# A change to a kernel

A Trainium2 kernel in Tile. Each change is traced through the code before it is run; then its result is given, and at the end why.

## The inputs

From the reference program:

~~~python
D_MODEL = 1024
BATCH = 1
SEQ = 1024
DEPTH = 1
N_META = 16
LEAD = 128
PAD = LEAD - N_META
EPS = 1e-6
GLA_HEADS = 4
GLA_DK = D_MODEL // 2
GLA_DV = D_MODEL
GLA_HK = GLA_DK // GLA_HEADS
GLA_HV = GLA_DV // GLA_HEADS
GLA_RANK = 16
GLA_NORMALIZER = 16.0
GLA_CHUNK = 64
SWA_HQ = 16
SWA_HKV = 2
SWA_HD = 64
SWA_GRP = SWA_HQ // SWA_HKV
SWA_WINDOW = 128
SWA_BLOCK = 128
SSD_DINNER = 2 * D_MODEL
SSD_HEADDIM = 64
SSD_HEADS = SSD_DINNER // SSD_HEADDIM
SSD_GROUPS = 4
SSD_HPG = SSD_HEADS // SSD_GROUPS
SSD_DSTATE = 128
SSD_CONV = 4
SSD_CHUNK = 128
SSD_XBC = SSD_DINNER + 2 * SSD_GROUPS * SSD_DSTATE
N_BRANCH = 3
D_FF = 4 * D_MODEL
IN_SIZES = (GLA_DK, GLA_DK, GLA_DV, GLA_DV, GLA_RANK,
            SWA_HQ * SWA_HD, SWA_HKV * SWA_HD, SWA_HKV * SWA_HD,
            SSD_DINNER, SSD_XBC, SSD_HEADS,
            N_BRANCH * D_MODEL)
N_IN = sum(IN_SIZES)
kernel_name = "hybrid_gla_swa_ssd_gated_merge"
_first_inputs = setup_inputs
~~~

The reference program's inputs, by name, type and shape:

~~~text
x: float32 [1, 1024, 1024]
meta_tokens: float32 [16, 1024]
norm_mix: float32 [1, 1024]
w_in: float32 [1, 1024, 12592]
b_gate: float32 [1, 3072]
gla_w_gate_up: float32 [1, 16, 512]
gla_b_gate_up: float32 [1, 512]
gla_norm: float32 [1, 256]
swa_sinks: float32 [1, 16]
ssd_conv_w: float32 [1, 4, 3072]
ssd_conv_b: float32 [1, 3072]
ssd_dt_bias: float32 [1, 32]
ssd_A_log: float32 [1, 32]
ssd_D: float32 [1, 32]
ssd_norm: float32 [1, 2048]
w_branch_gla: float32 [1, 1024, 1024]
w_branch_swa: float32 [1, 1024, 1024]
w_branch_ssd: float32 [1, 2048, 1024]
w_out: float32 [1, 1024, 1024]
norm_mlp: float32 [1, 1024]
w_mlp_in: float32 [1, 1024, 4096]
w_mlp_out: float32 [1, 4096, 1024]
final_norm: float32 [1024]
~~~

## The kernel

This version passes the check below. Parts that the changes do not touch are left out, as marked.

~~~python
from contextlib import ExitStack
import concourse.bass as bass
import concourse.tile as tile
from concourse import mybir
from concourse.masks import make_identity
from concourse._compat import with_exitstack
F32 = mybir.dt.float32
F32R = mybir.dt.float32r
U32 = mybir.dt.uint32
AF = mybir.ActivationFunctionType
ALU = mybir.AluOpType
PSUM = bass.MemoryType.PSUM
DRAM = bass.MemoryType.DRAM
P = 128
D = 1024
KD = D // P
SEQ = 1024
NM = 16
T = NM + SEQ
NT = SEQ // P
EPS = 1e-6
GQ, GK, GV, GR, GLR = 0, 512, 1024, 2048, 3072
SQ, SK, SV = 3088, 4112, 4240
MZ, MX, MDT, GATE = 4368, 6416, 9488, 9520
MB, MC = MX + 2048, MX + 2560
PIECES = ((0, 346), (346, 346), (692, 348))
CONV_PIECES = ((0, 346), (342, 350), (688, 352))
HALVES = ((NM, 512), (NM + 512, 512))
NEG = -1e38
ZA = 2
FG, FS, FE, FA = (1, 1, 1, 0), (1, 0, 1, 1), (1, 1, 1, 1), (0, 1)
HP = 600
def up(ap, axis, shape):
    return ap.unsqueeze(axis).broadcast_to(shape)
@with_exitstack
def hybrid_layer_kernel(ctx, tc, x, meta_tokens, norm_mix, w_in, b_gate, gla_w_gate_up, gla_b_gate_up,
                        gla_norm, swa_sinks, ssd_conv_w, ssd_conv_b, ssd_dt_bias, ssd_A_log, ssd_D, ssd_norm,
                        w_branch_gla, w_branch_swa, w_branch_ssd, w_out, norm_mlp, w_mlp_in, w_mlp_out,
                        final_norm, out):
    nc = tc.nc
    sub, add, mult, amax, amin = ALU.subtract, ALU.add, ALU.mult, ALU.max, ALU.min
    x2d = x[0]
    w_in2 = w_in[0]
    w_in_v = w_in2.rearrange("(k p) c -> p k c", p=P)
    out2d = out[0]
    const = ctx.enter_context(tc.tile_pool(name="const", bufs=1))
    wp = ctx.enter_context(tc.tile_pool(name="wp", bufs=2))
    dram = ctx.enter_context(tc.tile_pool(name="dram", bufs=1, space=DRAM))
    p1 = ctx.enter_context(ExitStack())
    acc = p1.enter_context(tc.tile_pool(name="acc", bufs=3, space=PSUM))
    sm = ctx.enter_context(tc.tile_pool(name="sm", bufs=4))
    def acc_tile():
        return acc.tile([P, 512], F32, tag="acc", name="acc_ps")
    def bank(pool, tag, bufs):
        return pool.tile([P, 512], F32, tag=tag, name=f"ps_{tag}", bufs=bufs)
    def bank_pool(name):
        return tc.tile_pool(name=name, bufs=1, space=PSUM, reuse_waits="tile")
    ident = const.tile([P, P], F32, name="ident")
    make_identity(nc, ident)
    mhalf = const.tile([P, 8], F32, name="mhalf")
    nc.gpsimd.memset(mhalf, -0.5)
    causal = const.tile([P, P], F32, name="causal")
    nc.gpsimd.memset(causal, 1.0)
    nc.gpsimd.affine_select(out=causal, in_=causal, pattern=[[1, P]], compare_op=ALU.is_ge, fill=0.0,
                            base=0, channel_multiplier=-1)
    causal_u = causal.bitcast(U32)
    def rstd_of(ss, n, name, rows=P, cols=1):
        ms = sm.tile([P, 8], F32, tag="ms", name="ms")
        nc.vector.tensor_scalar(ms[:rows, :cols], ss, 1.0 / n, EPS, op0=mult, op1=add)
        rs = sm.tile([P, 8], F32, tag="rs", name=name)
        nc.gpsimd.tensor_tensor(rs[:rows, :cols], ms[:rows, :cols], mhalf[:rows, :cols], ALU.pow)
        return rs[:rows, :cols]
    vec_src = ((norm_mlp, 8), (gla_norm, 2), (ssd_norm, 16), (b_gate, 24),
               (gla_b_gate_up, 4), (ssd_conv_b, 24))
    NV = sum(n for _, n in vec_src)
    vecs = const.tile([P, NV], F32, name="vecs")
    cw = const.tile([P, 4, 24], F32, name="cw")
# ... lines 78 to 82 left out
    def vec(nm, i):
        return vecs[:, offs[nm] + i:offs[nm] + i + 1]
    ogla = [dram.tile([P, SEQ], F32, name=f"ogla{i}") for i in range(8)]
    oswa = [dram.tile([256, SEQ], F32, name=f"oswa{i}") for i in range(4)]
    ossd = [dram.tile([512, SEQ], F32, name=f"ossd{g}") for g in range(4)]
    gated = [dram.tile([P, SEQ], F32, name=f"gate{i}") for i in range(24)]
    zd = [dram.tile([SEQ, 512], F32, name=f"zd{i}") for i in range(4)]
    acs_d = dram.tile([32, SEQ], F32, name="acs_d")
    dec_d = dram.tile([32, NT], F32, name="dec_d")
    def w_split(loads, cols, scales=None):
        raw = wp.tile([P, 2048], F32, tag="raw", name="w_raw")
        loads(raw)
        hi = wp.tile([P, 2048], F32R, tag="whi", name="w_hi")
        lo = wp.tile([P, 2048], F32R, tag="wlo", name="w_lo")
        if scales is not None:
            n = cols // len(scales)
            for i, sc in enumerate(scales):
                c = slice(i * n, (i + 1) * n)
                nc.scalar.activation(hi[:, c], raw[:, c], AF.Copy, scale=sc)
                nc.vector.scalar_tensor_tensor(out=lo[:, c], in0=raw[:, c], scalar=sc, in1=hi[:, c].bitcast(F32),
                                               op0=mult, op1=sub)
            return hi, lo
        h = cols // 2
        for c in (slice(0, h), slice(h, cols)):
            nc.scalar.copy(hi[:, c], raw[:, c])
            nc.vector.tensor_tensor(lo[:, c], raw[:, c], hi[:, c].bitcast(F32), sub)
        return hi, lo
    def w_cols(view, ranges, scales=None):
        tot = sum(n for _, n in ranges)
        def loads(raw):
            rv = raw[:, :KD * tot].rearrange("p (k c) -> p k c", k=KD)
            o = 0
            for c, n in ranges:
                nc.sync.dma_start(rv[:, :, o:o + n], view[:, :, c:c + n])
                o += n
        hi, lo = w_split(loads, KD * tot, scales)
        return (hi[:, :KD * tot].rearrange("p (k c) -> p k c", k=KD),
                lo[:, :KD * tot].rearrange("p (k c) -> p k c", k=KD))
    def mm3(ps, pairs):
        n = len(pairs)
        for i, (lh, ll, rh, rl) in enumerate(pairs):
            nc.tensor.matmul(ps, lhsT=lh, rhs=rh, start=(i == 0), stop=False)
            nc.tensor.matmul(ps, lhsT=lh, rhs=rl, start=False, stop=False)
            nc.tensor.matmul(ps, lhsT=ll, rhs=rh, start=False, stop=(i == n - 1))
    def evac_split(hi, lo, ps, scale):
        nc.scalar.activation(hi, ps, AF.Copy, scale=scale)
        nc.vector.scalar_tensor_tensor(out=lo, in0=ps, scalar=scale, in1=hi.bitcast(F32), op0=mult, op1=sub)
    with p1:
        hp = p1.enter_context(tc.tile_pool(name="hp", bufs=1, side="right"))
        fp = p1.enter_context(tc.tile_pool(name="fp", bufs=2, side="right"))
        hh = [hp.tile([P, T], F32R, name=f"hh{k}") for k in range(KD)]
        hl = [hp.tile([P, T], F32R, name=f"hl{k}") for k in range(KD)]
        def fm(w, off, width, pieces, evac):
            whi, wlo = w
            for c0, n in pieces:
                ps = acc_tile()
                mm3(ps[:width, :n], [(whi[:, k, off:off + width], wlo[:, k, off:off + width],
                                      hh[k][:, c0:c0 + n], hl[k][:, c0:c0 + n]) for k in range(KD)])
                evac(ps[:width, :n], c0, n)
        def tm(w, off, width, c0, n):
            whi, wlo = w
            ps = acc_tile()
            o = ps[:n, :width]
            for k in range(KD):
                h_h, h_l = hh[k][:, c0:c0 + n], hl[k][:, c0:c0 + n]
                nc.tensor.matmul(o, lhsT=h_h, rhs=whi[:, k, off:off + width], start=(k == 0), stop=False)
                nc.tensor.matmul(o, lhsT=h_h, rhs=wlo[:, k, off:off + width], start=False, stop=False)
                nc.tensor.matmul(o, lhsT=h_l, rhs=whi[:, k, off:off + width], start=False, stop=(k == KD - 1))
            return o
        def zw(g, i):
            return w_cols(w_in_v, ((MZ + g * 512 + i * 256, 256),))
        def zgen(g):
            for i in range(2):
                w = w_first if g == 0 and i == 0 else zw(g, i)
                for t in range(NT):
                    st = fp.tile([P, 256], F32, tag="zs", name="zst")
                    nc.scalar.activation(st, tm(w, 0, 256, NM + t * P, P), AF.Silu)
                    nc.scalar.dma_start(zd[g][t * P:(t + 1) * P, i * 256:(i + 1) * 256], st)
                    yield
        def ggen():
            for i in range(12):
                w = w_cols(w_in_v, ((GATE + i * 256, 256),))
                for j in range(2):
                    for piece in HALVES:
                        def ev(ps, c0, n, ct=2 * i + j):
                            st = fp.tile([P, 512], F32, tag="gs", name="gst")
                            nc.scalar.activation(st, ps, AF.Identity, bias=vec("bgate", ct))
                            nc.scalar.dma_start(gated[ct][:, c0 - NM:c0 - NM + n], st)
                        fm(w, j * P, P, (piece,), ev)
                yield
        zfillers = [zgen(g) for g in range(4)]
        gfiller = ggen()
        def run(it, n):
            for _ in range(n):
                if next(it, 0) == 0:
                    return
        def zfill(n, g=0):
            run(zfillers[g], n)
        def fill(n):
            run(gfiller, n)
        with tc.tile_pool(name="n1", bufs=9, reuse_waits="tile") as n1, bank_pool("bn1") as bk:
            def load_rows(src, rows):
                xt = n1.tile([P, D], F32, tag="xt", name="xt")
                nc.sync.dma_start(xt[:rows], src)
                return xt
            def norm_rows(xt, rows):
                h = n1.tile([P, D], F32, tag="h", name="h", bufs=6)
                ss = sm.tile([P, 1], F32, tag="ss", name="ss")
                nc.scalar.activation(h[:rows], xt[:rows], AF.Square, accum_out=ss[:rows])
                rs = rstd_of(ss[:rows], D, "rs1", rows)
                nc.vector.tensor_scalar(h[:rows], xt[:rows], rs, None, op0=mult)
                return h
            def group(t0, t1):
                hs = [norm_rows(xts[t], P) for t in range(t0, t1)]
                c0, n = NM + t0 * P, (t1 - t0) * P
                for k in range(KD):
                    ps = bank(bk, "a", 5)
                    for i, h in enumerate(hs):
                        nc.tensor.transpose(out=ps[:, i * P:(i + 1) * P], in_=h[:, k * P:(k + 1) * P],
                                            identity=ident)
                    evac_split(hh[k][:, c0:c0 + n], hl[k][:, c0:c0 + n], ps[:, :n], nmix[:, k:k + 1])
            xts = [load_rows(x2d[:P, :], P)]
            rows8 = n1.tile([8, P], F32, name="nrows", bufs=1)
            nc.sync.dma_start(rows8, norm_mix[0].rearrange("(k p) -> k p", p=P))
            w_first = zw(0, 0)
            xts += [load_rows(x2d[t * P:(t + 1) * P, :], P) for t in range(1, 4)]
            nmix = n1.tile([P, 8], F32, name="nmix", bufs=1)
            ps = bank(bk, "a", 5)
            nc.tensor.transpose(out=ps[:, :8], in_=rows8, identity=ident[:8, :8])
            nc.vector.tensor_copy(nmix, ps[:, :8])
            group(0, 1)
            rows = n1.tile([P, P], F32, name="vrows", bufs=1)
            r0 = 0
            for src, n in vec_src:
                nc.sync.dma_start(rows[r0:r0 + n, :], src[0].rearrange("(k p) -> k p", p=P))
                r0 += n
            ps = bank(bk, "a", 5)
            nc.tensor.transpose(out=ps[:, :NV], in_=rows[:NV, :], identity=ident[:NV, :NV])
            nc.vector.tensor_copy(vecs, ps[:, :NV])
            rows2 = n1.tile([P, P], F32, name="vrows2", bufs=1)
            nc.sync.dma_start(rows2[:96, :], ssd_conv_w[0].rearrange("j (k p) -> (j k) p", p=P))
            ps = bank(bk, "a", 5)
            nc.tensor.transpose(out=ps[:, :96], in_=rows2[:96, :], identity=ident[:96, :96])
            nc.vector.tensor_copy(cw.rearrange("p j k -> p (j k)"), ps[:, :96])
            group(1, 4)
            zfill(4)
            xts += [load_rows(x2d[t * P:(t + 1) * P, :], P) for t in range(4, NT)]
            group(4, 8)
            hm = norm_rows(load_rows(meta_tokens, NM), NM)
            for k in range(KD):
                ps = bank(bk, "a", 5)
                nc.tensor.transpose(out=ps[:, :NM], in_=hm[:NM, k * P:(k + 1) * P], identity=ident[:NM, :NM])
                evac_split(hh[k][:, :NM], hl[k][:, :NM], ps[:, :NM], nmix[:, k:k + 1])
            zfill(ZA)
        def gla():
            gc = es.enter_context(tc.tile_pool(name="gc", bufs=1, reuse_waits="tile"))
            gp = es.enter_context(tc.tile_pool(name="gp", bufs=1, reuse_waits="tile"))
            bk = es.enter_context(bank_pool("bgla"))
            wup = gc.tile([16, 512], F32, name="wup")
            nc.scalar.dma_start(wup, gla_w_gate_up[0])
            reset = gc.tile([P, T], F32, name="reset")
            nc.gpsimd.memset(reset, 1.0)
            nc.gpsimd.memset(reset[:, 0:1], 0.0)
            nc.gpsimd.memset(reset[:, NM:].rearrange("p (c t) -> p c t", t=64)[:, :, 0:1], 0.0)
            ats = []
            for i in range(3):
                a = gc.tile([P, P], F32, name=f"at{i}")
                nc.gpsimd.memset(a, 0.0)
                ats.append(a)
            for h in range(4):
                z = gp.tile([P, T], F32, tag="z", name="z")
                az = gp.tile([P, T], F32, tag="az", name="az")
                for c0, n in PIECES:
# ... lines 256 to 259 left out
                    nc.vector.tensor_scalar(z[:, c0:c0 + n], ps[:, :n], vec("bgk", h), 0.0, op0=add, op1=amin)
                nc.scalar.activation(az, az, AF.Exp, scale=-1.0)
                nc.scalar.activation(az, az, AF.Ln, bias=1.0)
                nc.vector.tensor_tensor(z, z, az, sub)
                G = gp.tile([P, T], F32, tag="G", name="G")
# ... lines 265 to 271 left out
                eg = gp.tile([P, SEQ], F32, tag="az", name="eg")
                nc.scalar.activation(eg, G[:, NM:], AF.Exp, scale=s16)
                kst = gp.tile([P, 8, 2, 64], F32, tag="kst", name="kst")
                kx = gp.tile([P, 8, 2, 64], F32, tag="kx", name="kx")
                ka = gp.tile([P, 8, 64], F32, tag="ka", name="ka")
                km = gp.tile([P, NM], F32, tag="km", name="km")
# ... lines 278 to 280 left out
                nc.vector.tensor_scalar(km, G[:, 0:NM], G[:, NM - 1:NM], -1.0, op0=sub, op1=mult)
                nc.scalar.activation(kx[:, :, 0, :], kx[:, :, 0, :], AF.Exp, scale=s16)
                nc.scalar.activation(kx[:, :, 1, :], Go, AF.Exp, scale=-s16)
                nc.scalar.activation(ka, Ge, AF.Exp, scale=-s16)
                nc.scalar.activation(kst, kst, AF.Exp, scale=s16)
                nc.scalar.activation(km, km, AF.Exp, scale=s16)
                egr = eg.rearrange("p (a b t) -> p a b t", b=2, t=64)
                dab = gp.tile([P, 8], F32, tag="dab", name="dab")
# ... lines 289 to 291 left out
                vm = gp.tile([NM, 256], F32, tag="vm", name="vm")
                nc.scalar.copy(vm, tm(wv, 0, 256, 0, NM))
                for t in range(NT):
                    vtt = gp.tile([P, 256], F32, tag="vt", name="vt", bufs=8)
                    nc.scalar.copy(vtt, tm(wv, 0, 256, NM + t * P, P))
                    vt.append(vtt)
                wr = w_cols(w_in_v, ((GR + h * 256, 256),))
                rt = []
                for t in range(NT):
                    rtt = gp.tile([P, 256], F32, tag="rt", name="rt", bufs=8)
                    nc.scalar.activation(rtt, tm(wr, 0, 256, NM + t * P, P), AF.Silu)
                    rt.append(rtt)
                wqk = w_cols(w_in_v, ((GK + h * P, P), (GQ + h * P, P)))
                kT = gp.tile([P, T], F32, tag="z", name="kT")
                def ek(ps, c0, n):
                    nc.scalar.copy(kT[:, c0:c0 + n], ps)
# ... lines 308 to 313 left out
                qd = gp.tile([P, SEQ], F32, tag="qd", name="qd")
                def eq(ps, c0, n):
                    nc.vector.scalar_tensor_tensor(out=qd[:, c0 - NM:c0 - NM + n], in0=ps, scalar=float(P) ** -0.5,
                                                   in1=eg[:, c0 - NM:c0 - NM + n], op0=mult, op1=mult)
                fm(wqk, P, P, HALVES, eq)
                qdr = qd.rearrange("p (a b t) -> p a b t", b=2, t=64)
                qx = gp.tile([P, 8, 2, 64], F32, tag="qx", name="qx")
                nc.gpsimd.tensor_copy(qx[:, :, 0, :], qdr[:, :, 0, :])
                nc.vector.tensor_tensor(qx[:, :, 1, :], qdr[:, :, 1, :], up(egr[:, :, 0, 63], 2, s8), mult)
                ktm = gp.tile([P, 8, P], F32, tag="ktm", name="ktm")
# ... lines 324 to 329 left out
                kmt = gp.tile([NM, P], F32, tag="kmt", name="kmt")
# ... lines 331 to 338 left out
                S = gp.tile([P, 256], F32, tag="S", name="S", bufs=2)
                nc.vector.tensor_copy(S, ps[:, :256])
                ogs = []
                for p in range(8):
# ... lines 343 to 355 left out
                    if p < 7:
                        psS = bank(bk, "S", 1)
                        nc.tensor.matmul(psS[:, :256], lhsT=ktm[:, p, :], rhs=vt[p], start=True, stop=True)
                        S2 = gp.tile([P, 256], F32, tag="S", name="S", bufs=2)
                        nc.vector.scalar_tensor_tensor(out=S2, in0=S, scalar=dab[:, p:p + 1], in1=psS[:, :256],
                                                       op0=mult, op1=add)
                        S = S2
                    og = gp.tile([P, 256], F32, tag="og", name="og", bufs=5)
                    ss = sm.tile([P, 1], F32, tag="ss", name="gss")
                    nc.scalar.activation(og, o, AF.Square, accum_out=ss)
                    rs = rstd_of(ss, 256, "grs")
                    nc.vector.scalar_tensor_tensor(out=og, in0=o, scalar=rs, in1=rt[p], op0=mult, op1=mult)
                    ogs.append(og)
                    if p % 4 == 3:
                        for c in range(2):
# ... lines 371 to 374 left out
                            st = gp.tile([P, 512], F32, tag="st", name="gst", bufs=2)
                            nc.scalar.activation(st, ps, AF.Copy, scale=vec("ngla", c))
                            nc.scalar.dma_start(ogla[2 * h + c][:, (p - 3) * P:(p + 1) * P], st)
                hpr.__exit__(None, None, None)
        def swa():
            sc = es.enter_context(tc.tile_pool(name="sc", bufs=1, reuse_waits="tile"))
            sp = es.enter_context(tc.tile_pool(name="sp", bufs=2, reuse_waits="tile"))
            bk = es.enter_context(bank_pool("bswa"))
            sinks = sc.tile([P, 16], F32, name="sinks")
            nc.scalar.dma_start(sinks, swa_sinks[0].partition_broadcast(P))
            m1 = sc.tile([P, 256], F32, name="m1")
            m0 = sc.tile([P, 144], F32, name="m0")
            nc.gpsimd.memset(m1, 0.0)
            nc.gpsimd.memset(m0, 0.0)
            def sel(ap, n, base, cm, step):
                nc.gpsimd.affine_select(out=ap, in_=ap, pattern=[[step, n]], compare_op=ALU.is_ge, fill=NEG,
                                        base=base, channel_multiplier=cm)
            sel(m1[:, 0:P], P, -1, -1, 1)
# ... lines 393 to 396 left out
            kT = sp.tile([P, T], F32, tag="pe", name="skT")
            vT = sp.tile([P, T], F32, tag="pe", name="svT")
# ... lines 399 to 401 left out
            for s in range(2):
                src, oth = slice(64 * s, 64 * s + 64), slice(64 - 64 * s, 128 - 64 * s)
                kh = sc.tile([P, T], F32R, name=f"kh{s}")
                kl = sc.tile([P, T], F32R, name=f"kl{s}")
# ... lines 406 to 408 left out
                nc.vector.tensor_tensor(kl[oth], kT[src], kh[src].bitcast(F32), sub)
                kk.append((kh, kl))
            vv = [sc.tile([P, NT, P], F32R, name=f"vv{s}") for s in range(2)]
            vvm = [sc.tile([NM, P], F32R, name=f"vvm{s}") for s in range(2)]
            def vsplit(dst, ps, s):
                nc.scalar.copy(dst[..., 0:64], ps[..., 64 * s:64 * s + 64])
                nc.vector.tensor_tensor(dst[..., 64:128], ps[..., 64 * s:64 * s + 64], dst[..., 0:64].bitcast(F32), sub)
# ... lines 416 to 427 left out
            for s in range(2):
                kh, kl = kk[s]
                for jg in range(2):
                    h0 = 8 * s + 4 * jg
                    w = w_cols(w_in_v, ((SQ + h0 * 64, 256),))
                    qq = [sp.tile([P, SEQ], F32R, tag="qq", name="qq", bufs=6) for _ in range(4)]
                    for j in range(2):
                        def ev(ps, c0, n, j=j):
                            c = slice(c0 - NM, c0 - NM + n)
                            q0, q1 = qq[2 * j][:, c], qq[2 * j + 1][:, c]
                            nc.scalar.activation(q0[0:64], ps[0:64], AF.Copy, scale=0.125)
                            nc.scalar.activation(q1[64:128], ps[64:128], AF.Copy, scale=0.125)
                            nc.vector.scalar_tensor_tensor(out=q0[64:128], in0=ps[0:64], scalar=0.125,
                                                           in1=q0[0:64].bitcast(F32), op0=mult, op1=sub)
                            nc.vector.scalar_tensor_tensor(out=q1[0:64], in0=ps[64:128], scalar=0.125,
                                                           in1=q1[64:128].bitcast(F32), op0=mult, op1=sub)
                        fm(w, j * P, P, HALVES, ev)
                    fill(FS[2 * s + jg])
                    for b in range(NT):
                      with tc.high_priority(offset=HP):
                        swa_block(sp, bk, sinks, m0, m1, kh, kl, vv[s], vvm[s], qq, h0, b)
        def swa_block(sp, bk, sinks, m0, m1, kh, kl, vv, vvm, qq, h0, b):
            if b == 0:
                kc, nk, msk, parts = 0, NM + P, m0, ((0, NM, vvm), (NM, P, vv[:, 0, :]))
            else:
                kc, nk, msk = NM + (b - 1) * P, 2 * P, m1
                parts = ((0, P, vv[:, b - 1, :]), (P, P, vv[:, b, :]))
            pe = sp.tile([P, 4, 256], F32, tag="pe", name="pe")
            mxs = sp.tile([P, 4], F32, tag="mxs", name="mxs")
            zs = sp.tile([P, 4], F32, tag="zs", name="zs")
            for jj in range(2):
# ... lines 459 to 463 left out
                for i in range(2):
                    j = 2 * jj + i
                    nc.vector.tensor_tensor_reduce(
                        out=pe[:, j, :nk], in0=ps[:, i * 256:i * 256 + nk], in1=msk, scale=1.0,
                        scalar=sinks[:, h0 + j:h0 + j + 1], op0=add, op1=amax, accum_out=mxs[:, j:j + 1])
            es_ = sp.tile([P, 4], F32, tag="es", name="es")
# ... lines 470 to 476 left out
            nc.vector.reciprocal(zs, zs)
            nc.gpsimd.tensor_tensor(pe[:, :, :nk], pe[:, :, :nk], up(zs, 2, [P, 4, nk]), mult)
            pso = bank(bk, "o", 1)
            for ip, (k0, n, v) in enumerate(parts):
# ... lines 481 to 483 left out
                pT = sp.tile([P, 2, 512], F32R, tag="pT", name="pT", bufs=3)
                nc.scalar.copy(pT[:n, 0, :], pst[:n])
                nc.vector.tensor_tensor(pT[:n, 1, :], pst[:n], pT[:n, 0, :].bitcast(F32), sub)
                for u in range(2):
                    nc.tensor.matmul(pso, lhsT=v, rhs=pT[:n, u, :], start=(ip == 0 and u == 0),
                                     stop=(ip == 1 and u == 1))
            t = sp.tile([64, 512], F32, tag="ot", name="ot")
            nc.scalar.copy(t, pso[64:128])
            nc.vector.tensor_tensor(t, pso[0:64], t, add)
            nc.sync.dma_start(oswa[h0 // 4].rearrange("(h d) t -> d h t", d=64)[:, :, b * P:(b + 1) * P],
                              t.rearrange("d (h t) -> d h t", h=4))
        def ssd(g):
            CH = 512
            zfill(1000, g)
            BF = ep.tile([P, T], F32, tag="BF", name="BF")
            CF = ep.tile([P, T], F32, tag="CF", name="CF")
            BT = ep.tile([P, NT + 1, P], F32, tag="BT", name="BT")
            xT = ep.tile([P, NT + 1, CH], F32, tag="xT", name="xT")
            def conv(w, off, ct, dst):
                def ev(ps, c0, n):
                    lead = 4 if c0 else 0
                    d0, m = c0 + lead, n - lead
                    nc.scalar.activation(dst[:, d0:d0 + m], ps[:, lead:], AF.Identity, scale=cw[:, 3, ct:ct + 1],
                                         bias=vec("cb", ct))
                    for j in range(2, -1, -1):
                        sh = 3 - j
                        o = 0 if lead else sh
                        d = dst[:, d0 + o:d0 + m]
                        nc.vector.scalar_tensor_tensor(out=d, in0=ps[:, lead + o - sh:n - sh], scalar=cw[:, j, ct:ct + 1],
                                                       in1=d, op0=mult, op1=add)
                    nc.scalar.activation(dst[:, d0:d0 + m], dst[:, d0:d0 + m], AF.Silu)
                fm(w, off, P, CONV_PIECES, ev)
            def to_tm(src, dst, c0):
                ps = bank(bk, "tr", 2)
                nc.tensor.transpose(out=ps[:NM, :P], in_=src[:, 0:NM], identity=ident)
                nc.vector.tensor_copy(dst[:NM, NT, c0:c0 + P], ps[:NM, :P])
                for b in range(2):
                    ps = bank(bk, "tr", 2)
                    for i in range(4):
                        t = 4 * b + i
                        nc.tensor.transpose(out=ps[:, i * P:(i + 1) * P], in_=src[:, NM + t * P:NM + (t + 1) * P],
                                            identity=ident)
                    nc.scalar.copy(dst[:, 4 * b:4 * b + 4, c0:c0 + P], ps.rearrange("p (a t) -> p a t", a=4))
            for i in range(2):
                w = w_cols(w_in_v, ((MX + g * CH + i * 256, 256),))
                for j in range(2):
                    xF = ep.tile([P, T], F32, tag="xF", name="xF", bufs=2)
# ... lines 531 to 537 left out
            def r3(ap):
                return ap.rearrange("p (h c) -> p h c", h=8)
            def tcol(t, a, rows=P):
                return up(tms[:rows, t, a * 32 + 8 * g:a * 32 + 8 * g + 8], 2, [rows, 8, 64])
            cb = ep.tile([P, NT, P], F32, tag="cb", name="cb")
            for b in range(2):
                ps = bank(bk, "tr", 2)
                for i in range(4):
                    cs = slice(NM + (4 * b + i) * P, NM + (4 * b + i + 1) * P)
                    nc.tensor.matmul(ps[:, i * P:(i + 1) * P], lhsT=BF[:, cs], rhs=CF[:, cs], start=True, stop=True)
                nc.vector.tensor_tensor(cb[:, 4 * b:4 * b + 4, :], ps.rearrange("p (a t) -> p a t", a=4),
                                        up(causal, 1, [P, 4, P]), mult)
            xe = ep.tile([P, CH], F32, tag="xe", name="xe", bufs=2)
            nc.vector.tensor_tensor(r3(xe[:NM]), r3(xT[:NM, NT, :]), tcol(NT, 3, NM), mult)
            ps = bank(bk, "y", 3)
            nc.tensor.matmul(ps, lhsT=BT[:NM, NT, :], rhs=xe[:NM], start=True, stop=True)
            S = ep.tile([P, CH], F32, tag="S", name="S", bufs=2)
            nc.vector.tensor_copy(S, ps)
            fill(FE[g])
            with tc.high_priority(offset=HP):
                for c in range(NT):
                    cs = slice(NM + c * P, NM + (c + 1) * P)
                    ab = ep.tile([P, 8, P], F32, tag="ab", name="ab", bufs=2)
                    nc.sync.dma_start(ab, acs_d[8 * g:8 * g + 8, c * P:(c + 1) * P].partition_broadcast(P))
                    zt = ep.tile([P, CH], F32, tag="zt", name="zt", bufs=2)
                    nc.sync.dma_start(zt, zd[g][c * P:(c + 1) * P, :])
                    nc.gpsimd.tensor_tensor(ab, ab, up(tms[:, c, 32 + 8 * g:40 + 8 * g], 2, [P, 8, P]), sub)
                    nc.vector.tensor_scalar(ab, ab, 0.0, None, op0=amin)
                    nc.scalar.activation(ab, ab, AF.Exp)
                    nc.vector.tensor_tensor(ab, ab, up(cb[:, c, :], 1, [P, 8, P]), mult)
                    xd = ep.tile([P, CH], F32, tag="xd", name="xd", bufs=2)
# ... lines 569 to 575 left out
                    y = ep.tile([P, CH], F32, tag="y", name="y", bufs=2)
                    nc.gpsimd.tensor_tensor(r3(y), r3(xT[:, c, :]), up(db[:, 8 * g:8 * g + 8], 2, s3), mult)
                    t2 = ep.tile([P, CH], F32, tag="t2", name="t2", bufs=1)
                    nc.vector.tensor_tensor(r3(t2), r3(psY), tcol(c, 2), mult)
                    nc.vector.tensor_tensor(y, y, psD, add)
                    nc.vector.tensor_tensor(y, y, t2, add)
                    if c < NT - 1:
                        xe = ep.tile([P, CH], F32, tag="xe", name="xe", bufs=2)
                        nc.gpsimd.tensor_tensor(r3(xe), r3(xT[:, c, :]), tcol(c, 3), mult)
                        psS = bank(bk, "y", 3)
                        nc.tensor.matmul(psS, lhsT=BT[:, c, :], rhs=xe, start=True, stop=True)
                        S2 = ep.tile([P, CH], F32, tag="S", name="S", bufs=2)
                        nc.gpsimd.tensor_tensor(r3(S2), r3(S), up(decb[:, 8 * g:8 * g + 8, c], 2, s3), mult)
                        nc.vector.tensor_tensor(S2, S2, psS, add)
                        S = S2
                    nc.vector.tensor_tensor(y, y, zt, mult)
                    ss = sm.tile([P, 1], F32, tag="ss", name="yss")
                    nc.scalar.activation(zt, y, AF.Square, accum_out=ss)
                    rs = rstd_of(ss, CH, "yrs")
                    nc.scalar.activation(y, y, AF.Copy, scale=rs)
                    ps = bank(bk, "tr", 2)
                    for i in range(4):
                        nc.tensor.transpose(out=ps[:, i * P:(i + 1) * P], in_=y[:, i * P:(i + 1) * P], identity=ident)
                    st = ep.tile([P, CH], F32, tag="st", name="yst", bufs=2)
# ... lines 600 to 603 left out
        lrT = es.enter_context(tc.tile_pool(name="gl", bufs=1)).tile([16, T], F32, name="lrT")
        tms = hp.tile([P, NT + 1, P], F32, name="tms")
        with tc.tile_pool(name="dtp", bufs=1, reuse_waits="tile") as dp, bank_pool("bdt") as bk:
            def loads(raw):
                rv = raw[:, :KD * 64].rearrange("p (k c) -> p k c", k=KD)
                nc.gpsimd.memset(rv[:, :, 16:32], 0.0)
                nc.sync.dma_start(rv[:, :, 0:16], w_in_v[:, :, GLR:GLR + 16])
                nc.sync.dma_start(rv[:, :, 32:64], w_in_v[:, :, MDT:MDT + 32])
            hi, lo = w_split(loads, KD * 64)
            w = (hi[:, :KD * 64].rearrange("p (k c) -> p k c", k=KD), lo[:, :KD * 64].rearrange("p (k c) -> p k c", k=KD))
            dtb = dp.tile([64, 1], F32, name="dtb")
            nc.scalar.dma_start(dtb[32:64, :], ssd_dt_bias[0].unsqueeze(1))
            an = dp.tile([64, 1], F32, name="an")
            nc.scalar.dma_start(an[32:64, :], ssd_A_log[0].unsqueeze(1))
            r = slice(32, 64)
            nc.scalar.activation(an[r], an[r], AF.Exp)
            nc.vector.tensor_scalar(an[r], an[r], -1.0, None, op0=mult)
            e = dp.tile([64, T], F32, name="dte")
            dt = dp.tile([64, T], F32, name="dt")
            def ev(ps, c0, n):
                nc.scalar.copy(lrT[:, c0:c0 + n], ps[0:16])
                nc.scalar.activation(e[r, c0:c0 + n], ps[r], AF.Abs, bias=dtb[r])
                nc.vector.tensor_scalar(dt[r, c0:c0 + n], ps[r], dtb[r], 0.0, op0=add, op1=amax)
            fm(w, 0, 64, PIECES, ev)
            wv_ = dp.tile([64, T], F32, name="dtw")
            ln = dp.tile([64, T], F32, name="dtl")
            nc.scalar.activation(e[r], e[r], AF.Exp, scale=-1.0)
            nc.vector.tensor_scalar(wv_[r], e[r], 1.0, None, op0=add)
            nc.scalar.activation(ln[r], wv_[r], AF.Ln)
# ... lines 633 to 638 left out
            stk = dp.tile([P, T], F32, name="stk")
            nc.vector.tensor_scalar(ln[r], dt[r], an[r], None, op0=mult)
            rst = dp.tile([64, T], F32, name="rst")
            nc.gpsimd.memset(rst[r], 1.0)
            nc.gpsimd.memset(rst[r, 0:1], 0.0)
            nc.gpsimd.memset(rst[r, NM:].rearrange("p (c t) -> p c t", t=P)[:, :, 0:1], 0.0)
            nc.vector.tensor_tensor_scan(out=stk[r], data0=rst[r], data1=ln[r], initial=0.0, op0=mult, op1=add)
            nc.scalar.copy(stk[0:32], dt[r])
            nc.scalar.activation(stk[64:96], stk[r], AF.Exp)
            sr = stk[r, NM:].rearrange("p (c t) -> p c t", t=P)
            nc.vector.tensor_tensor(wv_[r, NM:].rearrange("p (c t) -> p c t", t=P),
                                    sr[:, :, P - 1:P].broadcast_to([32, NT, P]), sr, sub)
            nc.vector.tensor_scalar(wv_[r, 0:NM], stk[r, 0:NM], stk[r, NM - 1:NM], -1.0, op0=sub, op1=mult)
            nc.scalar.activation(wv_[r], wv_[r], AF.Exp)
            nc.vector.tensor_tensor(stk[96:128], dt[r], wv_[r], mult)
            for t in range(NT + 1):
                ps = bank(bk, "tr", 4)
                c0, n = (NM + t * P, P) if t < NT else (0, NM)
                nc.tensor.transpose(out=ps[:n, :P], in_=stk[:, c0:c0 + n], identity=ident)
                nc.vector.tensor_copy(tms[:n, t, :], ps[:n, :P])
            nc.sync.dma_start(acs_d, stk[r, NM:])
            nc.sync.dma_start(dec_d.unsqueeze(2), stk[64:96, NM:].rearrange("p (c t) -> p c t", t=P)[:, :, P - 1:P])
        zfill(1000)
        decb = hp.tile([P, 32, NT], F32, name="decb")
        nc.sync.dma_start(decb, dec_d.partition_broadcast(P))
        db = hp.tile([P, 32], F32, name="db")
        nc.scalar.dma_start(db, ssd_D[0].partition_broadcast(P))
# ... lines 666 to 671 left out
        with tc.tile_pool(name="ep", bufs=1, reuse_waits="tile") as ep, bank_pool("bssd") as bk:
# ... lines 673 to 675 left out
        o01 = wp.tile([P, 2048], F32, tag="raw", name="o01")
        for k in range(2):
            nc.sync.dma_start(o01[:, k * SEQ:(k + 1) * SEQ], ogla[k])
    with ExitStack() as p2:
        tp = p2.enter_context(tc.tile_pool(name="tp", bufs=2, reuse_waits="tile"))
        op = p2.enter_context(tc.tile_pool(name="op", bufs=24, reuse_waits="tile"))
        mp = p2.enter_context(tc.tile_pool(name="mp", bufs=8, reuse_waits="tile"))
        pp = p2.enter_context(tc.tile_pool(name="pp", bufs=8, space=PSUM, reuse_waits="tile"))
        def ps_tile():
            return pp.tile([P, 512], F32, tag="pp", name="pp_ps")
        def hl_tile():
            return op.tile([P, 2, 512], F32R, tag="o", name="o")
        merged = [mp.tile([P, SEQ], F32, tag="m", name=f"mg{i}") for i in range(8)]
        def mm6(ps, w, j, xs, k, n):
            for t, st, sp_ in ((0, True, False), (1, False, True)):
                lh = w[t][:, k, j * P:(j + 1) * P]
                for b in range(2):
                    nc.tensor.matmul(ps[b], lhsT=lh, rhs=xs[b][:, 0, :], start=(st and k == 0),
                                     stop=(sp_ and k == n - 1))
                    if t == 0:
                        nc.tensor.matmul(ps[b], lhsT=lh, rhs=xs[b][:, 1, :], start=False, stop=False)
        def branch(src, br, wv, first, scales=None):
            o = []
            for k in range(KD):
                row = []
                if first and k < 2:
                    raw = o01[:, k * SEQ:(k + 1) * SEQ]
                else:
                    raw = tp.tile([P, SEQ], F32, tag="h2", name="o_raw", bufs=4)
                    nc.sync.dma_start(raw, src[k])
                for b in range(2):
                    t = hl_tile()
                    rb = raw[:, b * 512:(b + 1) * 512]
                    nc.scalar.copy(t[:, 0, :], rb)
                    nc.vector.tensor_tensor(t[:, 1, :], rb, t[:, 0, :].bitcast(F32), sub)
                    row.append(t)
                o.append(row)
            for i in range(4):
                w = w_cols(wv, ((i * 256, 256),), scales)
# ... lines 715 to 718 left out
                for j in range(2):
                    ct = 2 * i + j
                    for b in range(2):
                        g = tp.tile([P, 512], F32, tag="g", name="g", bufs=4)
                        nc.sync.dma_start(g, gated[8 * br + ct][:, b * 512:(b + 1) * 512])
                        nc.scalar.activation(g, g, AF.Sigmoid)
                        m = merged[ct][:, b * 512:(b + 1) * 512]
                        if first:
                            nc.vector.tensor_tensor(m, pss[j][b], g, mult)
                        else:
                            nc.vector.tensor_tensor(g, pss[j][b], g, mult)
                            nc.gpsimd.tensor_tensor(m, m, g, add)
        def kview(w):
            return w.rearrange("(k p) c -> p k c", p=P)
# ... lines 733 to 738 left out
        for b in range(2):
            for k in range(KD):
# ... lines 741 to 743 left out
                nc.vector.tensor_tensor(t[:, 1, :], m, t[:, 0, :].bitcast(F32), sub)
                mh.append(t)
        x2 = []
        for t in range(NT):
            xt = mp.tile([P, D], F32, tag="m", name=f"x2_{t}")
            nc.sync.dma_start(xt, x2d[t * P:(t + 1) * P, :])
            x2.append(xt)
        fnb = tp.tile([P, D], F32, name="fnb", bufs=1)
        nc.sync.dma_start(fnb, final_norm.partition_broadcast(P))
        def tm2(ps, lhs, rhs):
            n = len(lhs)
            for i in range(n):
                x, (rh, rl) = lhs[i], rhs[i]
                nc.tensor.matmul(ps, lhsT=x[:, 0], rhs=rh, start=(i == 0), stop=False)
                nc.tensor.matmul(ps, lhsT=x[:, 0], rhs=rl, start=False, stop=False)
                nc.tensor.matmul(ps, lhsT=x[:, 1], rhs=rh, start=False, stop=(i == n - 1))
        wout_v = kview(w_out[0])
        def wout(i, w, b):
            for t in range(4 * b, 4 * b + 4):
                ps = ps_tile()
                ts = slice((t % 4) * P, (t % 4 + 1) * P)
                tm2(ps[:, :256], [mh[8 * b + k][:, :, ts] for k in range(KD)],
                    [(w[0][:, k, :], w[1][:, k, :]) for k in range(KD)])
                xs = x2[t][:, i * 256:(i + 1) * 256]
                nc.vector.tensor_tensor(xs, ps[:, :256], xs, add)
        def row_rstd(t, sq):
            ss = sm.tile([P, 1], F32, tag="ss", name="ss2")
            nc.scalar.activation(sq, x2[t], AF.Square, accum_out=ss)
            return rstd_of(ss, D, "rs2")
        def norm2(b):
            hs = []
            for t in range(4 * b, 4 * b + 4):
                h = tp.tile([P, D], F32, tag="h2", name="h2", bufs=4)
                rs = row_rstd(t, h)
                nc.vector.tensor_scalar(h, x2[t], rs, None, op0=mult)
                hs.append(h)
            return hs
        def h2_split(hs):
            for k in range(KD):
                ps = ps_tile()
                for t in range(4):
                    nc.tensor.transpose(out=ps[:, t * P:(t + 1) * P], in_=hs[t][:, k * P:(k + 1) * P], identity=ident)
                t = hl_tile()
                evac_split(t[:, 0, :], t[:, 1, :], ps, vec("nmlp", k))
                h2.append(t)
        h2 = []
        for i in range(2):
# ... lines 791 to 801 left out
        NB = 16
        for blk in range(NB):
            w = w_cols(wmi_v, ((blk * 256, 256),))
            hid = {}
            for b in range(2):
                if blk == 0 and b == 1:
                    h2_split(norm2(1))
                for j in range(2):
# ... lines 810 to 812 left out
                    rl = tp.tile([P, 512], F32, tag="g", name="rl", bufs=4)
# ... lines 814 to 818 left out
                    hid[2 * j + b] = t
            def loads(raw, blk=blk):
                nc.sync.dma_start(raw.rearrange("p (k c) -> p k c", k=2), kview(w_mlp_out[0][blk * 256:(blk + 1) * 256, :]))
            wo = w_split(loads, 2048)
            for t in range(NT):
                b, ts = t // 4, slice((t % 4) * P, (t % 4 + 1) * P)
                for n in range(2):
                    ps = ps_tile()
                    tm2(ps, [hid[2 * j + b][:, :, ts] for j in range(2)],
                        [(wo[0][:, j * D + n * 512:j * D + (n + 1) * 512], wo[1][:, j * D + n * 512:j * D + (n + 1) * 512])
                         for j in range(2)])
                    c = slice(n * 512, (n + 1) * 512)
                    xs = x2[t][:, c]
                    nc.vector.tensor_tensor(xs, ps, xs, add)
                    if blk == NB - 1:
                        if n == 0:
                            y = tp.tile([P, D], F32, tag="h2", name="yout", bufs=4)
                            sq = sm.tile([P, 2], F32, tag="sq", name="sq")
                        nc.scalar.activation(y[:, c], xs, AF.Square, accum_out=sq[:, n:n + 1])
                if blk == NB - 1:
                    ss = sm.tile([P, 1], F32, tag="ss", name="ss3")
                    nc.vector.tensor_tensor(ss, sq[:, 0:1], sq[:, 1:2], add)
                    rs = rstd_of(ss, D, "rs3")
                    for n in range(2):
                        c = slice(n * 512, (n + 1) * 512)
                        nc.vector.scalar_tensor_tensor(out=y[:, c], in0=x2[t][:, c], scalar=rs, in1=fnb[:, c],
                                                       op0=mult, op1=mult)
                        nc.sync.dma_start(out2d[t * P:(t + 1) * P, c], y[:, c])
_INS = ['x', 'meta_tokens', 'norm_mix', 'w_in', 'b_gate', 'gla_w_gate_up', 'gla_b_gate_up', 'gla_norm',
        'swa_sinks', 'ssd_conv_w', 'ssd_conv_b', 'ssd_dt_bias', 'ssd_A_log', 'ssd_D', 'ssd_norm',
        'w_branch_gla', 'w_branch_swa', 'w_branch_ssd', 'w_out', 'norm_mlp', 'w_mlp_in', 'w_mlp_out',
        'final_norm']
_OUTS = [((1, 1024, 1024), 'float32')]
def kernel(**inputs):
    import numpy as _np
    import concourse.bacc as _bacc
    import concourse.tile as _tile
    from concourse import mybir as _mybir
    from concourse.bass_utils import run_bass_kernel_spmd as _run
    nc = _bacc.Bacc("TRN2", target_bir_lowering=False, num_devices=1)
    arrays, args = {}, []
    for name in _INS:
        a = _np.ascontiguousarray(inputs[name])
        arrays[f"in_{name}_dram"] = a
        args.append(nc.dram_tensor(f"in_{name}_dram", a.shape, _mybir.dt.from_np(a.dtype), kind="ExternalInput").ap())
    for i, (shape, dtype) in enumerate(_OUTS):
        dt = _mybir.dt.from_np(_np.dtype(dtype))
        args.append(nc.dram_tensor(f"out_{i}_dram", shape, dt, kind="ExternalOutput").ap())
    with _tile.TileContext(nc, schedule_with_timeline_sim=True) as tc:
        hybrid_layer_kernel(tc, *args)
    r = _run(nc, [arrays], core_ids=[0])
# ... lines 870 to 872 left out
~~~

## The check

Each version is built for the chip and then run in the instruction-level simulator with its race detector on. The run must end, and the outputs must be finite and agree with the reference within bounds. A version can fail by a data race, a semaphore race, a deadlock, NaN or inf, wrong values, a read of memory that it has not written, or a refusal by the build. The simulator fills memory that was never written with NaN and refuses most reads of bytes that still belong to an earlier tile. Tile gives a tile its slot at its first write; tiles of one tag take their slots in the order in which the code first writes them, while other ready work may be reordered; a deadlock over slots is found when the kernel is built.

## Change 1, to the kernel above

~~~diff
--- before.py
+++ after.py
@@ -27,7 +27,7 @@
 CONV_PIECES = ((0, 346), (342, 350), (688, 352))
 HALVES = ((NM, 512), (NM + 512, 512))
 NEG = -1e38
-ZA = 2
+ZA = 4
 FG, FS, FE, FA = (1, 1, 1, 0), (1, 0, 1, 1), (1, 1, 1, 1), (0, 1)
 HP = 600
 def up(ap, axis, shape):
@@ -153,7 +153,7 @@
             return w_cols(w_in_v, ((MZ + g * 512 + i * 256, 256),))
         def zgen(g):
             for i in range(2):
-                w = w_first if g == 0 and i == 0 else zw(g, i)
+                w = w_z0[i] if g == 0 else zw(g, i)
                 for t in range(NT):
                     st = fp.tile([P, 256], F32, tag="zs", name="zst")
                     nc.scalar.activation(st, tm(w, 0, 256, NM + t * P, P), AF.Silu)
@@ -204,7 +204,7 @@
             xts = [load_rows(x2d[:P, :], P)]
             rows8 = n1.tile([8, P], F32, name="nrows", bufs=1)
             nc.sync.dma_start(rows8, norm_mix[0].rearrange("(k p) -> k p", p=P))
-            w_first = zw(0, 0)
+            w_z0 = [zw(0, 0)]
             xts += [load_rows(x2d[t * P:(t + 1) * P, :], P) for t in range(1, 4)]
             nmix = n1.tile([P, 8], F32, name="nmix", bufs=1)
             ps = bank(bk, "a", 5)
@@ -226,6 +226,7 @@
             nc.vector.tensor_copy(cw.rearrange("p j k -> p (j k)"), ps[:, :96])
             group(1, 4)
             zfill(4)
+            w_z0.append(zw(0, 1))
             xts += [load_rows(x2d[t * P:(t + 1) * P, :], P) for t in range(4, NT)]
             group(4, 8)
             hm = norm_rows(load_rows(meta_tokens, NM), NM)
@@ -839,11 +840,20 @@
                     ss = sm.tile([P, 1], F32, tag="ss", name="ss3")
                     nc.vector.tensor_tensor(ss, sq[:, 0:1], sq[:, 1:2], add)
                     rs = rstd_of(ss, D, "rs3")
-                    for n in range(2):
-                        c = slice(n * 512, (n + 1) * 512)
-                        nc.vector.scalar_tensor_tensor(out=y[:, c], in0=x2[t][:, c], scalar=rs, in1=fnb[:, c],
-                                                       op0=mult, op1=mult)
-                        nc.sync.dma_start(out2d[t * P:(t + 1) * P, c], y[:, c])
+                    if t < NT - 3:
+                        nc.scalar.activation(y, x2[t], AF.Copy, scale=rs)
+                        nc.gpsimd.tensor_tensor(y, y, fnb, mult)
+                        nc.sync.dma_start(out2d[t * P:(t + 1) * P, :], y)
+                    else:
+                        for n in range(2):
+                            c = slice(n * 512, (n + 1) * 512)
+                            if t == NT - 2:
+                                nc.scalar.activation(y[:, c], x2[t][:, c], AF.Copy, scale=rs)
+                                nc.vector.tensor_tensor(y[:, c], y[:, c], fnb[:, c], mult)
+                            else:
+                                nc.vector.scalar_tensor_tensor(out=y[:, c], in0=x2[t][:, c], scalar=rs, in1=fnb[:, c],
+                                                           op0=mult, op1=mult)
+                            nc.sync.dma_start(out2d[t * P:(t + 1) * P, c], y[:, c])
 _INS = ['x', 'meta_tokens', 'norm_mix', 'w_in', 'b_gate', 'gla_w_gate_up', 'gla_b_gate_up', 'gla_norm',
         'swa_sinks', 'ssd_conv_w', 'ssd_conv_b', 'ssd_dt_bias', 'ssd_A_log', 'ssd_D', 'ssd_norm',
         'w_branch_gla', 'w_branch_swa', 'w_branch_ssd', 'w_out', 'norm_mlp', 'w_mlp_in', 'w_mlp_out',
~~~

### Trace

1. The diff, hunk by hunk.
 - `ZA = 4`: the second `zfill` in the norm block runs four steps instead of two.
 - `zgen`: for `g == 0` the weights come from `w_z0[i]` instead of `w_first` / `zw(0, 1)`.
 - `w_z0 = [zw(0, 0)]`: same load, new name. Tags `raw`, `whi`, `wlo` of pool `wp` (two slots each).
 - `w_z0.append(zw(0, 1))` after `zfill(4)`: the second weight block is loaded earlier, on the same three tags.
 - Final block: rows t = 0..4 use a ScalarE copy with scale, a GpSimd multiply and one full-row DMA. Row t = 6 uses ScalarE plus VectorE per half. Rows 5 and 7 keep the old instruction. Tiles touched: `y` (tag `h2`, 4 slots), `x2[t]`, `fnb`, `rs`, `out2d`.

2. Names and indices. Is `w_z0` bound before `zgen` reads it? `zfillers = [zgen(g) for g in range(4)]` only creates generators; the body starts at the first `next`. For g = 0 that is `zfill(4)`, after `w_z0 = [zw(0, 0)]`. The name is a local of the enclosing kernel function, as `w_first` was, so the closure finds it. When is `w_z0[1]` first indexed? `zfill(4)` yields t = 0..3 of i = 0. `zfill(ZA)` yields t = 4, 5, 6, 7 and stops suspended at the yield of t = 7. The ninth `next` comes in `zfill(1000)` after the dt block, and there i becomes 1 and `w_z0[1]` is read. The append stands right after `zfill(4)`, earlier than that. For g = 1..3, `zw(g, i)` is unchanged. No IndexError arises.

3. Are the columns read by the two extra steps written? `tm(w, 0, 256, NM + t * P, P)` for t = 6 and 7 reads `hh`/`hl` columns 784..911 and 912..1039. `group(4, 8)` writes c0 = 16 + 512 = 528, n = 512, thus 528..1039, for every k. It stands before `zfill(ZA)`. The meta columns 0..15 are not used by these steps. The reads find written data, and Tile records the dependency on `evac_split`.

4. Slots of `wp`. The allocation order of each of `raw`, `whi`, `wlo` is now:
 - `zw(0,0)`: slot 0.
 - `zw(0,1)`: slot 1, free at once, because no printed line before it takes more than the first block.
 - The dt block's `w_split(loads, KD * 64)`: needs slot 0 again.
 - The first block after `zfill(1000)`: needs slot 0 or slot 1, whichever is free.
 Question: can the dt block's allocation wait for a reader that comes later in the code? The readers of block 0 are `tm` for t = 0..7. With 4 + 4 steps all eight are emitted before the dt block. Had ZA remained 2, steps 6 and 7 would have followed the dt block while block 0 and block 1 both held slots, and the third allocation would have waited on a later reader, which is the cycle to fear. ZA = 4 gives exactly eight, so no reader of block 0 remains. The `raw` slots are released after their splits, which are earlier still.

5. Slot 1 next. The readers of `w_z0[1]` are the eight `tm` calls in `zfill(1000)`, placed after the `dtp` pool closes and before the branches' weights. The dt block takes only one `wp` block, in its printed lines; lines 633 to 638 are left out, and the printed lines around them handle only dt values. After `zfill(1000)` both slots have finished users in program order. Later `ssd(0)` calls `zfill(1000, 0)` on an exhausted generator; `next(it, 0)` returns 0 and `run` returns. Every wait points backward in code, so this ordering cannot form a cycle.

6. The other resources of the extra steps. Each `tm` takes an `acc` bank of three, and each `zst` one of two `zs` slots, released by its DMA to `zd[0]`. Inside the norm block PSUM holds 3 `acc` and 5 `a` banks, eight in all, unchanged. `xt` has nine slots for eight rows plus meta: unchanged. `zd[0][t*P:..., i*256:...]` is written once per (t, i) and read only in `ssd(0)`, after all 16 steps. Nothing grows in SBUF. Moving the load of `zw(0,1)` before the x rows 4..7 on the sync queue only delays those rows.

7. The final block, which rows take which path. NT = 8. `t < 5`: rows 0..4. Else: t = 5 takes the inner else, t = 6 takes the `NT - 2` arm, t = 7 the inner else. In the else arm both halves are stored; in the first arm the entire row is. So all 1024 x 1024 elements of the output are written, each once.

8. Data of rows 0..4. `y` was written by the two Square activations as scratch, in both halves, and `sq` is summed into `ss`. The new `nc.scalar.activation(y, x2[t], AF.Copy, scale=rs)` overwrites all 1024 columns. `x2[t]` has by then received both additions of block 15, since the code stands under `if blk == NB - 1` after the loop over n. `rs` is a [P,1] slice from `rstd_of`; the Trainium skill's ScalarE page allows a per-partition pointer scale, and SSD already issues Copy with `scale=rs`. Two ScalarE writes to `y` and the read after it are ordered by Tile, which tracks RAW, WAR and WAW.

9. The GpSimd multiply. `nc.gpsimd.tensor_tensor(y, y, fnb, mult)`: all fp32 in SBUF, shapes [128, 1024], no PSUM operand, so the ban on GpSimd touching PSUM is not met. In place with identical access patterns is elementwise, each core on its own 16 partitions. `fnb` is filled by DMA far earlier. The DMA from `y` depends on this multiply through Tile. Might the GpSimd queue stall in a cycle? It holds `pow` of row t, then the multiply of row t waiting on ScalarE, which waits on that same `pow`. Row t+1's `pow` needs only its own sums. If row 4's `y` waits for row 0's DMA, that DMA needs only earlier work. No cycle.

10. Row 6: ScalarE Copy on a half, then `nc.vector.tensor_tensor(y[:, c], y[:, c], fnb[:, c], mult)`; both SBUF inputs start at partition 0, so the two-input quadrant hazard does not apply. The result (x·rs)·fnb has the same order of products as the old instruction, so rounding stays at fp32 level.

11. Loop variables. The inner `for n` and `c` reuse names of the finished outer n loop; the next t restarts n at 0 and allocates new `y` and `sq`. Nothing stale is read.

12. Weighing. The riskiest place is the weight slot order: two z blocks held while the dt block asks for a third. It closes at `ZA = 4` with `zfill(4)`, which puts all eight readers of block 0 ahead of that request. The tail rewrite uses legal operands, and every row is covered. The left-out lines of branches do not touch the changed names as far as printed code shows. The forecast is that the version meets the check.

Verdict before the run: it passes the check (chance of passing: 94 in 100).

### Result

The version passed the check.

## Why change 1 passed

A near version deadlocked:

~~~text
DeadlockException: Deadlock detected!
Tile w_raw_1380 (needed by I-1381, InstDMACopy from kernel.py::116) is waiting for a slot of tag 'raw' of pool 'wp' (bufs=2); all of that tag's slots are held by w_raw_1129, w_raw_631.
Tile w_hi_635 (needed by I-637, InstTensorCopy from kernel.py::107) is waiting for a slot of tag 'whi' of pool 'wp' (bufs=2); all of that tag's slots are held by w_hi_161, w_hi_418.
If the tiles on a line above must be live at the same time, raise bufs= for their tag or give some of them another tag.
  line 877, in kernel: with _tile.TileContext(nc, schedule_with_timeline_sim=True) as tc:
~~~

From that version to this one:

~~~diff
--- before.py
+++ after.py
@@ -28,5 +28,5 @@
 HALVES = ((NM, 512), (NM + 512, 512))
 NEG = -1e38
-ZA = 2
+ZA = 4
 FG, FS, FE, FA = (1, 1, 1, 0), (1, 0, 1, 1), (1, 1, 1, 1), (0, 1)
 HP = 600
~~~

The place where this could most easily have broken is pool `wp`, two slots per tag. `w_z0.append(zw(0, 1))` makes two z weight blocks hold both `whi` and both `wlo` slots before the dt block calls `w_split(loads, KD * 64)`, a third request. That request can be met here if every reader of block 0 is written before it. Block 0 has eight readers, `tm` for t = 0..7. `zfill(4)` takes four and `ZA = 4` makes the later `zfill(ZA)` take the other four, so the slot frees.

The near version differs only in `ZA = 2`. There t = 6 and 7 run in `zfill(1000)`, after the dt block. Its message shows `w_hi_635` waiting for a slot of `whi`, held by `w_hi_161` and `w_hi_418`: likely the dt block's tile, block 0 and block 1. Tiles of one tag are first written in code order, and the `acc` banks of the dt block's `fm` stand in the code before those of t = 6 and 7, so these readers likely cannot run ahead of the dt block; the message does not list that wait. The `raw` line, `w_raw_1380` behind `w_raw_1129` and `w_raw_631`, is likely the same stall seen further on, since a `raw` slot is freed only after its split. The slot rule comes from the check's text; the message confirms it.

On a chip. No chip run of this version is shown, and a pass in the simulator leaves that open.

The trace in hindsight. The forecast was right. Step 4 decided it: "ZA = 4 gives exactly eight, so no reader of block 0 remains", and it also predicted the cycle with `ZA = 2`, which the near version's run shows. Step 5 rested partly on left-out lines 633 to 638, taken to hold only dt values; step 12 leaned on left-out lines of the branches. The pass settles both for slots at the build. It also settles, in the simulator only, the doubts about the GpSimd multiply and the row split in steps 7 to 10.

To carry over. To carry over, for slots: when a weight load is moved earlier in a two-slot pool, count the readers of the older block that are written before the next request on that tag; if the newer block still has readers after that request, all readers of the older block must stand before it or be able to run ahead of it, unless `bufs=` is raised or another tag is given.
